# A change to a kernel

A Trainium2 kernel in raw Bass. Each change is traced through the code before it is run; then its result is given, and at the end why.

## The inputs

From the reference program:

~~~python
D_MODEL = 2048
BATCH = 1
SEQ = 256
DEPTH = 1
DEC_BATCH = 8
DEC_SEQ = 1
PAST_LEN = 1024
PAGE_SIZE = 128
N_HEADS = 8
HEAD_DIM = 64
V_DIM = 2 * HEAD_DIM
ATTN_QK = N_HEADS * 2 * HEAD_DIM
ATTN_WIDTH = N_HEADS * V_DIM
D_CONV = 1024
CONV_WIDTH = 3
D_FF = 5632
ROPE_THETA = 500000.0
ROT_DIM = HEAD_DIM // 4
Q_BLOCK = 128
LN_EPS = 1e-5
NEG_INF = -1e30
DEEPNORM_ALPHA = (2.0 * DEPTH) ** 0.25
DEEPNORM_BETA = (8.0 * DEPTH) ** -0.25
SPLIT_SIZES = (ATTN_QK, ATTN_QK, ATTN_WIDTH, D_CONV, D_CONV, D_CONV, D_MODEL, D_MODEL)
SPLIT_OFFSETS = [int(o) for o in np.cumsum(SPLIT_SIZES)[:-1]]
D_IN = int(sum(SPLIT_SIZES))
kernel_name = 'hybrid_diffattn_shortconv_macaron_deepnorm_step'
_drawn_inputs = setup_inputs
def setup_inputs(seed: int = 0) -> dict:
    key = jax.random.key(seed)
    ks = jax.random.split(key, 24)
    n_pages = PAST_LEN // PAGE_SIZE
    n_used = DEC_BATCH * n_pages
    n_pool = n_used + (n_used + 3) // 4
    def nrm(k, shape, scale):
        return jax.random.normal(k, shape, jnp.float32) * scale
    return {
        'x_prompt': nrm(ks[0], (BATCH, SEQ, D_MODEL), 1.0),
        'x_sample': nrm(ks[1], (DEC_BATCH, DEC_SEQ, D_MODEL), 1.0),
        'cache_k': nrm(ks[2], (DEPTH, n_pool, PAGE_SIZE, N_HEADS, V_DIM), 1.0),
        'cache_v': nrm(ks[3], (DEPTH, n_pool, PAGE_SIZE, N_HEADS, V_DIM), 1.0),
        'state_conv': nrm(ks[4], (DEPTH, DEC_BATCH, CONV_WIDTH - 1, D_CONV), 1.0),
        'page_table': jax.random.permutation(ks[5], n_pool)[:n_used].reshape(DEC_BATCH, n_pages).astype(jnp.int32),
        'ln_g': 1.0 + nrm(ks[6], (DEPTH, 3, D_MODEL), 0.02),
        'ln_b': nrm(ks[7], (DEPTH, 3, D_MODEL), 0.02),
        'ffn1_w_gate': nrm(ks[8], (DEPTH, D_MODEL, D_FF), D_MODEL ** -0.5),
        'ffn1_w_up': nrm(ks[9], (DEPTH, D_MODEL, D_FF), D_MODEL ** -0.5),
        'ffn1_w_down': nrm(ks[10], (DEPTH, D_FF, D_MODEL), D_FF ** -0.5 * DEEPNORM_BETA),
        'w_in': nrm(ks[11], (DEPTH, D_MODEL, D_IN), D_MODEL ** -0.5),
        'conv_w': nrm(ks[12], (DEPTH, CONV_WIDTH, D_CONV), CONV_WIDTH ** -0.5),
        'lambda_q1': nrm(ks[13], (DEPTH, HEAD_DIM), 0.1),
        'lambda_k1': nrm(ks[14], (DEPTH, HEAD_DIM), 0.1),
        'lambda_q2': nrm(ks[15], (DEPTH, HEAD_DIM), 0.1),
        'lambda_k2': nrm(ks[16], (DEPTH, HEAD_DIM), 0.1),
        'subln_g': 1.0 + nrm(ks[17], (DEPTH, V_DIM), 0.02),
        'w_attn_out': nrm(ks[18], (DEPTH, ATTN_WIDTH, D_MODEL), ATTN_WIDTH ** -0.5 * DEEPNORM_BETA),
        'w_conv_out': nrm(ks[19], (DEPTH, D_CONV, D_MODEL), D_CONV ** -0.5 * DEEPNORM_BETA),
        'w_o': nrm(ks[20], (DEPTH, D_MODEL, D_MODEL), D_MODEL ** -0.5 * DEEPNORM_BETA),
        'ffn2_w_gate': nrm(ks[21], (DEPTH, D_MODEL, D_FF), D_MODEL ** -0.5),
        'ffn2_w_up': nrm(ks[22], (DEPTH, D_MODEL, D_FF), D_MODEL ** -0.5),
        'ffn2_w_down': nrm(ks[23], (DEPTH, D_FF, D_MODEL), D_FF ** -0.5 * DEEPNORM_BETA),
    }
def setup_inputs(seed=0):
    import zlib
    import numpy as np
    out = dict(_drawn_inputs(seed))
    spreads = {}
    factors = {'lambda_q1': 7.841, 'lambda_k1': 8.0, 'lambda_q2': 7.725, 'lambda_k2': 8.0, 'subln_g': 8.0}
    for name, (base, spread) in spreads.items():
        noise = np.random.default_rng([zlib.crc32(name.encode()), seed]).standard_normal(out[name].shape)
        drawn = base * np.exp(spread * noise) if base else spread * noise
        out[name] = __import__('jax').numpy.asarray(drawn.astype(out[name].dtype))
    for name, factor in factors.items():
        out[name] = (out[name] * factor).astype(out[name].dtype)
    return out
~~~

## The kernel

This version passes the check below. Parts that the changes do not touch are left out, as marked.

~~~python
import itertools
from contextlib import ExitStack, contextmanager
import numpy as np
import concourse.bass as bass
from concourse import mybir
ALU = mybir.AluOpType
ACT = mybir.ActivationFunctionType
F32 = mybir.dt.float32
F32R = mybir.dt.float32r
I32 = mybir.dt.int32
AX = mybir.AxisListType.X
P = 128
D = 2048
T = 256
B = 8
N = T + B
F = 5632
HEADS, HD, VD = 8, 64, 128
DC = 1024
PAGE, PAGES = 128, 8
DT, FT, AT = D // P, F // P, DC // P
KC, MC = 2, 4
RING = 4
LEAD = 3
WARM = 10
WC = MC * P
ALPHA = 2.0 ** 0.25
# ... lines 28 to 38 stand in the diff
ROT = 8
SLOTS = PAGES + 1
PT = 2
PAGE_SLOTS = 9
SEQS = 4
GROUPS = B // SEQS
HEAD_STATS = 22
LATE = DT - MC
# ... lines 47 to 52 left out
    def add(self, by=1):
# ... lines 54 to 80 left out
def program(nc, a, out):
    with ExitStack() as ctx:
        def sem(name):
            return ctx.enter_context(nc.semaphore(name))
# ... lines 85 to 94 left out
        TILE = N * 4
# ... lines 96 to 99 left out
        y_norm = at("y_norm", [P, DT, N], F32, x_at + DT * TILE)
# ... lines 101 to 103 left out
        ident = at("ident", [P, P])
        ones = at("ones", [P, P])
# ... lines 106 to 116 left out
        pick = at("pick", [P, GROUPS, HEADS, SEQS])
# ... lines 118 to 120 left out
        one_sum = at("one_sum", [P, N])
        sq_sum = at("sq_sum", [P, N])
# ... lines 123 to 125 left out
        mean_sq = at("mean_sq", [P, N])
        rstd = at("rstd", [P, N])
        two_sum = at("two_sum", [P, KC, N], F32, mean_at)
        eps = at("eps", [P, 2])
# ... lines 130 to 154 left out
        s_sums = at("s_sums", [P, DC], F32, area)
# ... lines 156 to 161 left out
        o_all = z_q
# ... lines 163 to 200 left out
        o_new = at("o_new", [P, HEADS, B], F32, ln_at + 1536)
# ... lines 202 to 209 left out
        ps = ctx.enter_context(nc.psum_tensor("ps", [P, 8, 512], F32))
# ... lines 211 to 226 left out
        out_of = [sem("out_of_banks0"), sem("out_of_banks1")]
# ... lines 228 to 231 left out
        dve_step = sem("dve_step")
# ... lines 233 to 236 left out
        ln_first_sum = sem("ln_first_sum")
        ln_shifted = sem("ln_shifted")
        ln_squared = sem("ln_squared")
        ln_partial = sem("ln_partial")
# ... lines 241 to 246 stand in the diff
        ln_scaled = sem("ln_scaled")
        ln_out = sem("ln_out")
        y_from_act = sem("y_from_act")
        y_from_dve = sem("y_from_dve")
        y_from_pool = sem("y_from_pool")
        ln_mean_copied = sem("ln_mean_copied")
# ... lines 253 to 306 left out
        seqs_out = sem("seqs_out")
# ... lines 308 to 321 left out
        q_scratch = nc.dram_tensor("q_scratch", [B, DC], F32, kind="Internal").ap()
        block = ctx.enter_context(nc.Block())
        K_CH, H_CH, A_CH = DT // KC, FT // KC, AT // KC
        FFN_PAIRS = F // WC
        OUT_PAIRS = D // WC // 2
        C_PAIRS = 3 * DC // (2 * WC)
        G_PAIRS = 2 * D // (2 * WC)
        CONSTS, MADE = 16 * 7, 13
        SHIFT_AFTER, SUMS_AFTER = 1, 1
        RAW_STEPS = DT + 2
        PAIRS_EARLY = PAIRS - 1
        PANELS = []
        for name, w, col, count, chunks in (
                ("k", "w_in", DC, 2, K_CH), ("v", "w_in", 2 * DC, 2, K_CH), ("c", "w_in", 3 * DC, 6, K_CH),
                ("conv_gate", "w_in", 6 * DC + D, 4, K_CH), ("conv_out", "w_conv_out", 0, 4, A_CH),
                ("attn_gate", "w_in", 6 * DC, 4, K_CH)):
            for i in range(count):
# ... lines 339 to 345 stand in the diff
        K_MULT = [9 + 3 * j // 2 if j < 50 else 84 + 19 * (j - 50) // 10 for j in range(PAGES_K)]
        SOFTMAX = [K_MULT[PAGES_K // 2 - 1] + 2, K_MULT[-1] + 2]
        SOFTMAX_BANKS = (7, 6), (4, 5)
        NEW_TOKEN = 12, 10
        V_STEP = 72, 78, 88, 94, 100, 107, 113, 120, 123, 127, 131, 134, 137, 140, 144, 147
        SUMS_OUT = [V_STEP[PAGES * (g + 1) - 1] for g in range(GROUPS)]
# ... lines 352 to 354 left out
        NORMED = (0, 1, 2), (3, 4), (5, 6, 7)
        NORM = [HEAD[heads[-1]] + VALUES + 5 for heads in NORMED]
# ... lines 357 to 372 left out
        def _(sp):
# ... lines 374 to 379 left out
            def x_pair(i):
                two = slice(KC * i, KC * (i + 1))
# ... lines 382 to 419 left out
            def pages(x):
                for i, (_, kind, n_) in enumerate(PAGE_ORDER):
# ... lines 422 to 429 left out
                    if i >= PAGE_SLOTS:
                        _, was, m = PAGE_ORDER[i - PAGE_SLOTS]
                        if was == "k":
                            sp.wait_ge(k_free, m + 1)
                        else:
                            sp.wait_ge(v_free, m // SEQS + 1)
# ... lines 436 to 451 left out
            for i in range(PAIRS - 2):
                two = slice(KC * i, KC * (i + 1))
                if KC * i in POOL_SHIFTS:
                    sp.wait_ge(y_from_pool, KC)
# ... lines 456 to 462 stand in the diff
            sp.wait_ge(conv_stored, 16 * 2)
        @block.gpsimd
        def _(pool):
            nc.gpsimd.memset(ones[:], 1.0).then_inc(made, 1)
            nc.gpsimd.memset(ident[:], 0.0).then_inc(made, 1)
            nc.gpsimd.memset(mask[:], 0.0).then_inc(made, 1)
            nc.gpsimd.memset(eps[:, 0:1], LN_EPS / ALPHA ** 2).then_inc(made, 1)
            nc.gpsimd.memset(eps[:, 1:2], LN_EPS).then_inc(made, 1)
            nc.gpsimd.memset(pick[:], 0.0).then_inc(made, 1)
            pool.wait_ge(made, 6)
            nc.gpsimd.affine_select(out=ident[:], in_=ident[:], compare_op=ALU.not_equal, fill=1.0, base=0,
# ... lines 474 to 477 left out
            for g in range(GROUPS):
                for part in range(2):
                    if part == 1:
                        pool.wait_ge(made, 10 + 2 * g)
                    nc.gpsimd.affine_select(out=pick[:, g], in_=pick[:, g], compare_op=ALU.not_equal, fill=1.0,
# ... lines 483 to 519 left out
            for i in POOL_CENTRES:
                two = y[:, KC * i:KC * (i + 1)]
# ... lines 522 to 528 left out
        def _(pe):
            n = Count()
            uses = [Count(), Count()]
# ... lines 532 to 543 left out
            def panel_chunk(banks, hi, lo, c, chunks, ready=None, first_bank=None, last_bank=None):
                pe.wait_ge(w_lo_ready, n.add() + RING)
                s = (n.n - 1) % RING
                if c == 0 and ready is not None:
                    for k in range(KC):
                        pe.wait_ge(*ready(k))
                        for m in range(MC):
                            if k == 0:
                                bank_free(banks, m, first_bank, last_bank)
                            mm = products(banks, s, m, k, hi, lo, k, False)
# ... lines 554 to 557 left out
                for m in range(MC):
                    if c == 0:
                        bank_free(banks, m, first_bank, last_bank)
                    for k in range(KC):
                        kt = c * KC + k
                        mm = products(banks, s, m, k, hi, lo, kt, kt == chunks * KC - 1)
# ... lines 564 to 574 left out
            def side_by_side(hi, lo, chunks, ready):
                for k in range(KC):
                    for s in range(2):
# ... lines 578 to 582 left out
                        for m in range(MC):
                            if k == 0:
                                bank_free(s, m, None, None)
                            mm = products(s, s, m, k, hi, lo, k, False)
# ... lines 587 to 591 left out
            def panel_by_tile(banks, hi, lo, chunks):
# ... lines 593 to 598 left out
                for m in range(MC):
                    for c, s in zip((chunks - 2, chunks - 1), slots):
                        for k in range(KC):
                            kt = c * KC + k
                            mm = products(banks, s, m, k, hi, lo, kt, kt == chunks * KC - 1)
# ... lines 604 to 616 left out
            def first_panels(k):
                for banks, c in itertools.product(range(2), range(K_CH)):
# ... lines 619 to 623 left out
                    for m in range(MC):
# ... lines 625 to 627 left out
                        for kk in range(KC):
# ... lines 629 to 633 left out
                            mm = nc.tensor.matmul(acc, wl, hi, start=False, stop=(kt == DT - 1))
                        if m == MC - 1:
                            mm.then_inc(w_used, 1)
                        elif c == K_CH - 1:
                            mm.then_inc(tile_done, 1)
                    if banks == 0 and c == SUMS_AFTER:
                        pe.wait_ge(ln_partial, 2 * k)
                        pe.wait_ge(out_of[1], uses[1](MC))
                        all_features(MC, one_sum[:], True, True).then_inc(ln_sums, 1)
                        all_features(MC + 1, sq_sum[:], True, True).then_inc(ln_sums, 1)
# ... lines 644 to 651 left out
                done = 1 + FFN_PAIRS * (k - 1)
                out_and_norm(norm, h_hi, h_lo, H_CH, ready=lambda kt: (h_ready, done + kt // MC + 1))
            def banks_free():
                for banks in range(2):
# ... lines 656 to 661 stand in the diff
                        pe.wait_ge(ln_first, k)
                        all_features(0, one_sum[:], True, True).then_inc(ln_first_sum, 1)
                panel(0, hi, lo, chunks, ready=ready)
                panel(1, hi, lo, chunks, after=first_tiles)
                panel(0, hi, lo, chunks, first_bank=(ln_shifted, 3 * k - 2))
                if k < NORMS:
                    panel(1, hi, lo, chunks)
                    return
# ... lines 670 to 681 stand in the diff
                                             z[:, t, j * P:(j + 1) * P], ident[:])
                mm.then_inc(turned, 1)
            def to_rows():
                nc.tensor.transpose(ps[0:ROWS, 4, 0:P], s_cols[:], ident[:]).then_inc(turned, 1)
            pe.sem_inc(w_used, RING)
            for banks in range(2):
                pe.sem_inc(out_of[banks], MC)
            pe.wait_ge(made, 1)
            for _ in range(WARM):
                nc.tensor.matmul(ps[:, 2 * MC - 1, 0:P], ones[:], ones[:], start=True, stop=True)
            ffn(1, 0, 1)
            first_panels(1)
            def prompt_scores(h):
# ... lines 695 to 699 left out
                if h > NORMED[0][-1]:
                    pe.wait_ge(o_turned, sum(h > heads[-1] for heads in NORMED))
                    pe.wait_ge(o_new_ready, sum(x + new < HEAD[h] for x, new in zip(SOFTMAX, NEW_TOKEN)))
                for c in range(2):
                    q, k = z_q[c * HD:(c + 1) * HD, h], z_k[c * HD:(c + 1) * HD, h]
                    nc.tensor.matmul(ps[:, 4 + c, 0:P], q[:, 0:P], k[:, 0:P], start=True, stop=True)
                    mm = nc.tensor.matmul(ps[:, 4 + c, P:3 * P], q[:, P:T], k[:, 0:T], start=True, stop=True)
                mm.then_inc(sc_done, 1)
            def turn_attention(h):
                pe.wait_ge(at_ready, h + 1)
                for b in range(3):
                    mm = nc.tensor.transpose(ps[:, 4, b * P:(b + 1) * P], attn[:, b], ident[:])
# ... lines 712 to 718 left out
            def turn_out(i):
                pe.wait_ge(o_normed, i + 1)
                for k in range(len(NORMED[i]) * PT):
                    mm = nc.tensor.transpose(ps[:, 4 + k // 4, (k % 4) * P:(k % 4 + 1) * P],
                                             o_tok[:, k // PT, k % PT], ident[:])
                mm.then_inc(o_kept, 1)
            def page_values(step):
# ... lines 726 to 731 left out
                for half in range(2):
                    for k in range(SEQS):
                        at_page = PAD * (1 - g) + (k * SLOTS + j) * 2 * HEADS
                        rows = slice(k * P // SEQS, (k + 1) * P // SEQS)
                        mm = nc.tensor.matmul(ps[rows, 6 + half], s_flat[:, at_page:at_page + P // SEQS].bitcast(F32),
# ... lines 737 to 739 left out
            def middle(x):
# ... lines 741 to 766 left out
                for g in range(GROUPS):
                    turn, sums = SOFTMAX_BANKS[g]
                    if x == SOFTMAX[g] - 1:
# ... lines 770 to 772 left out
                        nc.tensor.transpose(ps[0:64, turn, 0:P], s_max[:], ident[:]).then_inc(ss_turned, 1)
                    if x == SOFTMAX[g] + 1:
                        pe.wait_ge(ss_diag, g + 1)
                        nc.tensor.matmul(ps[:, turn, 0:64], ones[0:64], s_diag[:], start=True, stop=True).then_inc(ss_bcast, 1)
                    if x == SOFTMAX[g] + 7:
                        pe.wait_ge(ss_sums, g + 1)
                        nc.tensor.matmul(ps[:, sums, 0:64], ones[:], s_max[:], start=True, stop=True).then_inc(ss_den, 1)
                    if x == SOFTMAX[g] + NEW_TOKEN[g]:
                        pe.wait_ge(ss_attn, g + 1)
                        nc.tensor.matmul(ps[:, sums, 0:SEQS * HEADS], ones[:], s_attn(g)[:, :, PAGES], start=True, stop=True
# ... lines 783 to 788 left out
                        if step == PAGES:
                            pe.wait_ge(ss_split, 2)
                            pe.wait_ge(sums_kept, 1)
                        page_values(step)
# ... lines 793 to 800 stand in the diff
                    nc.tensor.matmul(ps[:, 7, 0:B * HEADS], ones[:], o_sqs[:], start=True, stop=True).then_inc(os_sumsq, 1)
            x = 0
            for name, i, _, _, chunks in PANELS:
                if name == "conv_out" and i == 0:
                    pe.wait_ge(yc_ready, 2)
                hi, lo = (yc_hi, yc_lo) if name == "conv_out" else (x_hi, x_lo)
                for c in range(chunks):
                    panel_chunk(0, hi, lo, c, chunks, ready=x_split(DT) if x < K_CH else None)
# ... lines 809 to 812 left out
            ffn(2, 2 * DT, 3)
        @block.scalar
        def _(sc):
# ... lines 816 to 835 left out
            def first_chunks():
                for k in range(KC):
                    for s in range(2):
# ... lines 839 to 845 left out
                        if s == 0:
                            sc.wait_ge(x_in_first if k == 0 else x_in[0], 16)
                            nc.scalar.activation(x_hi[:, k], y_norm[:, k], ACT.Copy
                                                 ).then_inc(x_hi_first if k == 0 else x_hi_ready, 1)
            def hi_pair(k, i):
                if k == 0:
                    two = slice(KC * i, KC * (i + 1))
                    sc.wait_ge(x_in[i], 16)
                    nc.scalar.activation(x_hi[:, two], y_norm[:, two], ACT.Copy).then_inc(x_hi_ready, 1)
                    return
                for t in range(KC * i, KC * (i + 1)):
                    sc.wait_ge(ln_scaled, (k - 1) * DT + t + 1)
# ... lines 858 to 864 stand in the diff
                    split_hi(2)
                    hi_pair(0, i)
                split_hi(3)
            def raw_tiles(k, tiles):
                for t in tiles:
                    nc.scalar.activation(raw[:, raw_slot(t, 0), 0:N], y[:, t], ACT.Copy,
                                         scale=ln_g[:, k - 1, t:t + 1]).then_inc(raw_hi_ready, 1)
            def first_panel_out(banks, func, dst):
                for m in range(MC):
                    sc.wait_ge(first_scaled, scaled.add())
                    nc.scalar.activation(dst[:, m], dst[:, m], func, bias=first_wg[:, banks, m, 1:2]).then_inc(first_out, 1)
# ... lines 876 to 879 left out
            def up_out(i, before, chunks):
                split_hi(before)
                at_.skip_panel(1, chunks)
                h_high(i, (out_of[1], out_n[1]()))
# ... lines 884 to 910 left out
            def out_and_norm(k, chunks):
# ... lines 912 to 932 left out
                for m in range(MC):
                    sc.wait_ge(out_of[1], out_n[1](m + 1 - MC))
                    square(slice(DT - MC + m, DT - MC + m + 1))
                if k < NORMS:
                    split_hi(1)
                    nc.scalar.activation(late_columns(0), late_gb(k), ACT.Copy).then_inc(raw_hi_ready, 1)
                    raw_tiles(k, range(LATE, DT))
                    split_hi(1)
                    sc.wait_ge(ln_mean, k)
                    nc.scalar.activation(mean_sq[:], mean[:], ACT.Square).then_inc(ln_mean_sq, 1)
                    split_hi(1)
                    sc.wait_ge(ln_var, k)
                    nc.scalar.activation(rstd[:], sq_sum[:], ACT.Sqrt, bias=eps[:, 0:1]).then_inc(ln_std, 1)
                    split_hi(1)
                    for i in range(PAIRS_EARLY):
                        hi_pair(k, i)
# ... lines 949 to 952 left out
                                first_panel_out(0, ACT.Identity, z_q)
                            else:
                                first_panel_out(0, ACT.Silu, first_gu[:, 0])
                            split_hi(1)
# ... lines 957 to 966 stand in the diff
                                         scale=ln_g[:, k - 1, t:t + 1]).then_inc(y_from_act, 1)
                two = slice(DT - 2 * KC, DT - KC)
                sc.wait_ge(y_from_act, len(ACT_SHIFTS))
                sc.wait_ge(y_from_dve, 1)
                sc.dma_start(out["y_t"].rearrange("(t p) n -> p t n", p=P)[:, two], y_norm[:, two]).then_inc(y_stored, 16)
            def tokens(dst, bank):
                k = tokens.n = tokens.n + 1
                sc.wait_ge(turned, k)
                nc.scalar.activation(dst, ps[:, bank:bank + 2].rearrange("p b n -> p (b n)"), ACT.Copy).then_inc(tok_ready, 1)
# ... lines 976 to 978 left out
                nc.scalar.activation(dst, ps[0:ROWS, 4, 0:P], ACT.Copy).then_inc(tok_ready, 1)
            tokens.n = 0
            for k in range(KC):
                sc.dma_start(y_norm[:, k], a["x_t"][:, k]).then_inc(x_in_first if k == 0 else x_in[0], 16)
# ... lines 983 to 988 stand in the diff
            def prompt_exp(h):
                sc.wait_ge(sc_max, h + 1)
                for part in range(2):
                    for c in range(2):
                        blocks = prob[:, c, 0:1] if part == 0 else prob[:, c, 1:3]
                        i = 2 * part + c
                        nc.scalar.activation(blocks, blocks, ACT.Exp, bias=stats[:, h, 4 + i:5 + i],
# ... lines 996 to 1000 left out
            def prompt_out(h):
                i = next(i for i, heads in enumerate(NORMED) if h in heads)
# ... lines 1003 to 1005 left out
                for part in range(2):
                    o = ps[:, 5, part * VD:(part + 1) * VD]
# ... lines 1008 to 1035 left out
            for x in range(LEAD, MIDDLE + LEAD):
# ... lines 1037 to 1105 left out
                for half in range(2):
                    if x == CONV + 20 + half:
                        sc.wait_ge(conv_done, half + 1)
                        four = slice(MC * half, MC * (half + 1))
                        nc.scalar.activation(yc_hi[:, four], conv_o[:, four], ACT.Copy).then_inc(conv_hi, 1)
                if x == SUMS_OUT[0] + LEAD + 1:
# ... lines 1112 to 1115 left out
                    nc.scalar.activation(s_sums[:], ps[:, 6:8].rearrange("p c n -> p (c n)"), ACT.Copy,
                                         scale=group_rows[:, 0:1]).then_inc(sums_kept, 1)
# ... lines 1118 to 1120 left out
                if x == BY_HEAD + 7:
                    sc.wait_ge(os_sumsq, 1)
                    nc.scalar.activation(o_sqs[:], ps[:, 7, 0:B * HEADS], ACT.Sqrt,
                                         bias=eps[:, 1:2], scale=1.0 / VD).then_inc(os_std, 1)
# ... lines 1125 to 1133 left out
            with loop(sc, OUT_PAIRS, *at_.steps(A_CH), (panels_m, 2)) as i:
                for banks in range(2):
# ... lines 1136 to 1138 left out
                    four = bass.ds(i * 8 + MC * banks, MC)
# ... lines 1140 to 1144 left out
        def _(v):
# ... lines 1146 to 1150 left out
            def then(ins):
                ins.then_inc(dve_step, 1)
                v.wait_ge(dve_step, own.add())
# ... lines 1154 to 1182 left out
            def over_tiles(x, tiles):
                return x.rearrange("p (a n) -> p a n", a=1).broadcast_to([P, tiles, N])
# ... lines 1185 to 1190 left out
            def centre(i):
                two = y[:, KC * i:KC * (i + 1)]
# ... lines 1193 to 1197 left out
            def first_chunks():
                for k in range(KC):
                    for s in range(2):
# ... lines 1201 to 1207 left out
                        if s == 0:
                            v.wait_ge(x_hi_first if k == 0 else x_hi_ready, 1)
                            V.tensor_tensor(x_lo[:, k], y_norm[:, k], x_hi[:, k].bitcast(F32),
                                            ALU.subtract).then_inc(x_ready, 1)
            def lo_pair(k, i):
                if k == 0:
                    two = slice(KC * i, KC * (i + 1))
                    v.wait_ge(x_hi_ready, i + 1)
                    V.tensor_tensor(x_lo[:, two], y_norm[:, two], x_hi[:, two].bitcast(F32),
                                    ALU.subtract).then_inc(x_ready, KC)
                    return
                for t in range(KC * i, KC * (i + 1)):
                    v.wait_ge(ln_out, (k - 1) * DT + t + 1)
                    V.scalar_tensor_tensor(x_lo[:, t], y_norm[:, t], ln_b[:, k - 1, t:t + 1], x_hi[:, t].bitcast(F32),
                                           ALU.add, ALU.subtract).then_inc(x_ready, 1)
            def constants():
# ... lines 1224 to 1227 left out
                                    ALU.mult).then_inc(lam_prod_ready, 1)
                for g in range(GROUPS):
                    V.tensor_reduce(group_rows[:, g:g + 1], pick[:, g].rearrange("p h s -> p (h s)"), AX, ALU.add
                                    ).then_inc(rows_ready, 1)
# ... lines 1232 to 1238 stand in the diff
                    split_lo(2)
                split_lo(2)
            def raw_tiles(k, tiles):
                for t in tiles:
                    v.wait_ge(raw_hi_ready, RAW_STEPS * (k - 1) + t + (2 if t < LATE else 3))
                    V.scalar_tensor_tensor(raw[:, raw_slot(t, 1), 0:N], y[:, t], ln_g[:, k - 1, t:t + 1],
                                           raw[:, raw_slot(t, 0), 0:N].bitcast(F32), ALU.mult, ALU.subtract).then_inc(raw_ready, 1)
            def norm_and_apply(k, chunks, factor):
                residual_panel(1, chunks, 3 * MC, factor)
                v.wait_ge(out_of[1], out_n[1]())
                sum_four(one_sum, y, 3 * MC).then_inc(ln_partial, 1)
                v.wait_ge(ln_partial, 2 * k - 1)
                v.wait_ge(ln_squared, 7 * k)
                sum_four(sq_sum, y_norm, 3 * MC).then_inc(ln_partial, 1)
                split_lo(2)
                v.wait_ge(ln_sums, 2 * k)
                V.tensor_scalar(mean[:], ps[:, MC, 0:N], 1.0 / D, None, ALU.mult).then_inc(ln_mean, 1)
                v.wait_ge(raw_hi_ready, RAW_STEPS * (k - 1) + LATE + 2)
                V.tensor_tensor(late_columns(1), late_gb(k), late_columns(0).bitcast(F32), ALU.subtract).then_inc(raw_ready, 1)
                raw_tiles(k, range(LATE, LATE + KC))
                v.wait_ge(ln_mean_sq, k)
                V.scalar_tensor_tensor(sq_sum[:], ps[:, MC + 1, 0:N], 1.0 / D, mean_sq[:], ALU.mult,
                                       ALU.subtract).then_inc(ln_var, 1)
# ... lines 1262 to 1294 left out
            def out_and_norm(k, chunks, factor):
# ... lines 1296 to 1318 left out
                for p in range(1, 3):
# ... lines 1320 to 1323 left out
                    then(sum_four(one_sum, y, MC * p))
# ... lines 1325 to 1327 left out
                    v.wait_ge(ln_squared, 7 * k - 6 + p)
                    then(sum_four(sq_sum, y_norm, MC * p))
# ... lines 1330 to 1337 left out
                def add_squares(m, signal=None):
                    v.wait_ge(ln_squared, 7 * k - 3 + m)
                    ins = V.tensor_tensor(sq_sum[:], sq_sum[:], y_norm[:, DT - MC + m], ALU.add)
                    if signal is None:
                        then(ins)
                    else:
# ... lines 1344 to 1349 stand in the diff
                    if m < MC - 2:
# ... lines 1351 to 1379 stand in the diff
                    V.tensor_scalar(y_norm[:, t], y_norm[:, t], ln_g[:, k - 1, t:t + 1], ln_b[:, k - 1, t:t + 1],
                                    ALU.mult, ALU.add).then_inc(y_from_dve, 1)
            def ffn_pair(i, chunks):
                at_.skip_panel(0, chunks)
                up_out(i, 2 * K_CH - chunks, lambda m: (out_of[0], out_n[0](m + 1 - MC)))
            def up_out(i, chunks, gate):
                for m in range(MC):
                    v.wait_ge(*gate(m))
                    wait_tile(m, chunks)
                    V.tensor_tensor(hid[:, m], hid[:, m], ps[:, MC + m, 0:N], ALU.mult).then_inc(out_of[1], 1)
# ... lines 1390 to 1392 left out
            def h_low(i):
                v.wait_ge(h_hi_ready, panels_h.add())
                V.tensor_tensor(h_lo[:, bass.ds(i * MC, MC)], hid[:],
                                h_hi[:, bass.ds(i * MC, MC)].bitcast(F32), ALU.subtract).then_inc(h_ready, 1)
# ... lines 1397 to 1444 left out
            def rope_sample(rows):
                x = rows.rearrange("p (g d) -> p g d", d=HD)
                x1, x2 = x[:, :, 0:ROT], x[:, :, ROT:2 * ROT]
                cos, sin = (rope_cs[:, f].rearrange("p (a r) -> p a r", a=1).broadcast_to([ROWS, 2, ROT]) for f in range(2))
# ... lines 1449 to 1452 left out
                V.tensor_tensor(x1, rope_t[:, 0], rope_t[:, 1], ALU.subtract)
                V.tensor_tensor(x2, rope_t[:, 2], rope_t[:, 3], ALU.add).then_inc(s_roped, 1)
            def rope_prompt():
                for f in range(2):
                    ins = V.tensor_tensor(rot_t[:, f], rot[:], rot_cs[:, f].rearrange("p (a n) -> p a n", a=1)
                                          .broadcast_to([P, 2, T]), ALU.mult)
                then(ins)
                V.tensor_tensor(rot[:, 0], rot_t[:, 0, 0], rot_t[:, 1, 1], ALU.subtract)
                V.tensor_tensor(rot[:, 1], rot_t[:, 0, 1], rot_t[:, 1, 0], ALU.add).then_inc(roped, 1)
# ... lines 1462 to 1467 stand in the diff
            split_lo(1)
            first_means(1, z_q[:, MC:AT], first_scaled)
            def prompt_max(h):
                v.wait_ge(sc_done, h + 1)
                if h >= 1:
                    v.wait_ge(at_ready, h)
                then(V.scalar_tensor_tensor(prob[:].rearrange("p c b k -> p c (b k)"), ps[:, 4:6, 0:3 * P], SCALE,
                                            mask[:].rearrange("p (a b) k -> p a (b k)", a=1).broadcast_to([P, 2, 3 * P]),
# ... lines 1476 to 1480 left out
            def prompt_attn(h):
# ... lines 1482 to 1484 left out
                sums = stats[:, h, 8:12].rearrange("p (i c) -> p i c", c=2)
# ... lines 1486 to 1488 left out
                for i, b in ((0, slice(0, 1)), (1, slice(1, 3))):
                    ins = V.scalar_tensor_tensor(attn[:, b].rearrange("p b k -> p (b k)"),
# ... lines 1491 to 1494 left out
            def head_norm(i):
                heads = slice(NORMED[i][0], NORMED[i][-1] + 1)
                v.wait_ge(o_std, i + 1)
                rstd = stats[:, heads, 20:22]
# ... lines 1499 to 1518 left out
            def softmax(x, g):
                first = SOFTMAX[g]
                turn, sums = SOFTMAX_BANKS[g]
# ... lines 1522 to 1560 left out
            def conv(x):
                taps = [conv_state[:, :, :, 0], conv_state[:, :, :, 1], u[:, :, T:N]]
                for half in range(2):
                    four = slice(MC * half, MC * (half + 1))
# ... lines 1565 to 1569 left out
                    if x == CONV + 5 + 2 * half:
                        for t in range(MC * half, MC * (half + 1)):
                            ins = V.tensor_scalar(conv_o[:, t, 0:T], u[:, t, 0:T], conv_w[:, 2, t:t + 1], None, ALU.mult)
                        then(ins)
                    for back in (1, 2):
                        if x == CONV + 5 + 4 * back + 2 * half:
                            for t in range(MC * half, MC * (half + 1)):
                                ins = V.scalar_tensor_tensor(conv_o[:, t, back:T], u[:, t, 0:T - back], conv_w[:, 2 - back, t:t + 1],
# ... lines 1578 to 1586 left out
                if x == CONV + 2:
                    V.tensor_copy(conv_new[:, :, :, 0], conv_state[:, :, :, 1]).then_inc(conv_new_ready, 1)
                    V.tensor_copy(conv_new[:, :, :, 1], u[:, :, T:N]).then_inc(conv_new_ready, 1)
                    for j in range(3):
                        ins = V.tensor_tensor(conv_t[:, j], taps[j],
# ... lines 1592 to 1607 left out
            for x in range(LEAD, MIDDLE + LEAD):
# ... lines 1609 to 1643 left out
                if x == V_TURN + 7:
# ... lines 1645 to 1654 left out
                for g in range(GROUPS):
                    softmax(x, g)
                conv(x)
                if x == SUMS_OUT[1] + LEAD + 1:
                    v.wait_ge(v_free, 2 * PAGES)
                    v.wait_ge(sums_kept, 1)
                    V.scalar_tensor_tensor(s_sums[:], ps[:, 6:8].rearrange("p c n -> p (c n)"), group_rows[:, 1:2], s_sums[:],
                                           ALU.mult, ALU.add).then_inc(sums_ready, 1)
# ... lines 1663 to 1670 stand in the diff
                    V.scalar_tensor_tensor(o_all[:, :, T:N], o_all[:, :, T:N], subln[:],
                                           o_sqs[:].rearrange("p (h b) -> p h b", b=B), ALU.mult, ALU.mult).then_inc(o_scaled, 1)
                t = (x - (MIDDLE + LEAD - A_CH)) * KC
                if t >= 0:
                    v.wait_ge(o_hi_ready, t // KC + 1)
                    V.tensor_tensor(o_lo[:, t:t + KC], o_all[:, t:t + KC], o_hi[:, t:t + KC].bitcast(F32),
                                    ALU.subtract).then_inc(o_split, 1)
            panels_m = Count()
            with loop(v, OUT_PAIRS, *at_.steps(A_CH), (panels_m, 2)) as i:
                for banks in range(2):
                    split_lo(A_CH - 1)
                    for m in range(MC):
                        wait_tile(m, A_CH)
                        g = sig_attn[:, bass.ds(i * 8 + (MC * banks + m), 1)].rearrange("p a n -> p (a n)")
                        V.tensor_tensor(g, g, ps[:, 4 * banks + m, 0:N], ALU.mult).then_inc(out_of[banks], 1)
                        out_n[banks].add()
                    v.wait_ge(out_of[banks], out_n[banks]())
                    four = bass.ds(i * 8 + MC * banks, MC)
                    V.tensor_tensor(sig_conv[:, four], sig_conv[:, four], sig_attn[:, four], ALU.add).then_inc(m_sum, 1)
                    split_lo(1)
                    v.wait_ge(m_hi_ready, panels_m.add())
                    V.tensor_tensor(m_lo[:, four], sig_conv[:, four], m_hi[:, four].bitcast(F32), ALU.subtract).then_inc(m_ready, 1)
# ... lines 1693 to 1697 left out
    both = np.stack([np.cos(ang), np.sin(ang)]).astype(np.float32)
# ... lines 1699 to 1704 left out
def kernel(**inputs):
# ... lines 1706 to 1732 left out
    heads = (HEADS, VD)
# ... lines 1734 to 1738 left out
~~~

## The check

Each version is built for the chip and then run in the instruction-level simulator with its race detector on. The run must end, and the outputs must be finite and agree with the reference within bounds. A version can fail by a data race, a semaphore race, a deadlock, NaN or inf, wrong values, a read of memory that it has not written, or a refusal by the build. The simulator fills memory that was never written with NaN and refuses most reads of bytes that still belong to an earlier tile.

## Change 1, to the kernel above

~~~diff
--- before.py
+++ after.py
@@ -28,11 +28,12 @@
 LN_EPS = 1e-5
 NORMS = 3
 PAIRS = DT // KC
+POOL_CENTRES = (1, 3, 4, 5, 6)
+BLOCKS, BLOCK, QUARTER = 3, 88, 32
+ACT_SHIFTS = (0, 1, 2, 3, 4, 5, 6, 7, 8, 9, 12, 14)
+POOL_SHIFTS = (10, 11)
+DVE_SHIFTS = (13, 15)
 ROWS = B * AT
-POOL_CENTRES = (2, 3, 4, 5, 6, 7)
-ACT_SHIFTS = (0, 1, 2, 3, 4, 5, 6, 7, 8, 9, 12)
-POOL_SHIFTS = (10, 11)
-DVE_SHIFTS = (13, 14, 15)
 LAMBDA_INIT = 0.8 - 0.6
 SCALE = HD ** -0.5
 NEG = -1e30
@@ -241,6 +242,8 @@
         ln_sums = sem("ln_sums")
         ln_mean = sem("ln_mean")
         ln_mean_sq = sem("ln_mean_sq")
+        ln_inverse = sem("ln_inverse")
+        ln_spread = sem("ln_spread")
         ln_centred = sem("ln_centred")
         ln_var = sem("ln_var")
         ln_std = sem("ln_std")
@@ -339,7 +342,7 @@
                 PANELS.append((name, i, w, col + i * WC, chunks))
         MIDDLE = sum(chunks for *_, chunks in PANELS)
         CHUNKS_BEFORE = FFN_PAIRS * 2 * K_CH + 2 * OUT_PAIRS * H_CH + 2 * K_CH
-        Q_TURN, K_TURN, V_TURN, LAMBDA_SUM = 2, 2 * K_CH, 4 * K_CH + 2, 11
+        Q_TURN, K_TURN, V_TURN, LAMBDA_SUM = 2, 2 * K_CH, 4 * K_CH + 2, 2 * K_CH
         Q_ROPE, K_ROPE, ROT_BACK = 17, 26, 4 * 16
         LATE_STORES = 149
         PAGES_K, STEP_PAGES = B * PAGES, SEQS
@@ -456,7 +459,8 @@
                 else:
                     sp.wait_ge(y_from_act, KC * (i + 1))
                 sp.dma_start(y_out[:, two], y_norm[:, two]).then_inc(y_stored, 16)
-            sp.wait_ge(y_from_dve, 3)
+            sp.wait_ge(y_from_act, len(ACT_SHIFTS))
+            sp.wait_ge(y_from_dve, 2)
             sp.dma_start(y_out[:, DT - KC:DT], y_norm[:, DT - KC:DT]).then_inc(y_stored, 16)
             sp.wait_ge(y_stored, 16 * PAIRS)
             sp.wait_ge(kv_stored, 16 * 2)
@@ -656,6 +660,11 @@
                     pe.wait_ge(out_of[banks], uses[banks](MC))
             def all_features(bank, x, start, stop):
                 return nc.tensor.matmul(ps[:, bank, 0:N], ones[:], x, start=start, stop=stop)
+            def by_block(bank, x, start, stop):
+                for j in range(BLOCKS):
+                    mm = nc.tensor.matmul(ps[QUARTER * j:QUARTER * (j + 1), bank, 0:BLOCK], ones[:, 0:QUARTER],
+                                          x[:, BLOCK * j:BLOCK * (j + 1)], start=start, stop=stop, skip_group_check=True)
+                return mm
             def out_and_norm(k, hi, lo, chunks, ready=None):
                 def first_tiles(c):
                     if c == SHIFT_AFTER:
@@ -670,12 +679,21 @@
                 panel_by_tile(1, hi, lo, chunks)
                 pe.wait_ge(ln_partial, 2 * k - 1)
                 all_features(0, one_sum[:], True, False)
+                by_block(1, one_sum[:], True, False)
+                pe.wait_ge(ln_squared, 7 * k - 1)
+                by_block(2, y_norm[:, DT - 2], True, False)
+                pe.wait_ge(out_of[1], uses[1](MC))
+                by_block(1, y[:, DT - 1], False, True).then_inc(ln_sums, 1)
                 pe.wait_ge(ln_partial, 2 * k)
-                all_features(1, sq_sum[:], True, False)
-                pe.wait_ge(out_of[1], uses[1](MC))
-                all_features(0, y[:, DT - 1], False, True).then_inc(ln_sums, 1)
+                by_block(2, sq_sum[:], False, False)
                 pe.wait_ge(ln_squared, 7 * k)
-                all_features(1, y_norm[:, DT - 1], False, True).then_inc(ln_sums, 1)
+                by_block(2, y_norm[:, DT - 1], False, True).then_inc(ln_sums, 1)
+                all_features(0, y[:, DT - 1], False, True).then_inc(ln_mean, 1)
+                pe.wait_ge(ln_inverse, 1)
+                for j in range(BLOCKS):
+                    row = slice(QUARTER * j, QUARTER * j + 1)
+                    mm = nc.tensor.matmul(ps[:, 1 + j, 0:BLOCK], ones[row], rstd[row, 0:BLOCK], start=True, stop=True)
+                mm.then_inc(ln_spread, 1)
             def to_tokens(z, j, bank):
                 for t in range(AT):
                     mm = nc.tensor.transpose(ps[:, bank + t // 4, (t % 4) * P:(t % 4 + 1) * P],
@@ -793,8 +811,8 @@
                 if x == BY_HEAD:
                     pe.wait_ge(sums_ready, 1)
                     for h in range(HEADS):
-                        mm = nc.tensor.matmul(ps[:, 6, h * B:(h + 1) * B].rearrange("p (g k) -> p g k", g=GROUPS),
-                                              s_sums[:, h * VD:(h + 1) * VD], pick[:, :, h], start=True, stop=True)
+                        at_col = (h % MC) * (P - 1)
+                        mm = nc.tensor.transpose(ps[:, 6 + h // MC, at_col:at_col + P], s_sums[:, h * VD:(h + 1) * VD], ident[:])
                     mm.then_inc(by_head, 1)
                 if x == BY_HEAD + 3:
                     pe.wait_ge(os_square, 1)
@@ -858,7 +876,6 @@
                     nc.scalar.activation(x_hi[:, t], y_norm[:, t], ACT.Identity,
                                          bias=ln_b[:, k - 1, t:t + 1]).then_inc(ln_out, 1)
             def split_with_x():
-                hi_pair(0, 1)
                 split_hi(1)
                 hi_pair(0, 2)
                 for i in range(3, PAIRS):
@@ -957,10 +974,12 @@
                     split_hi(1)
                     return
                 sc.wait_ge(ln_sums, 2 * k - 1)
-                nc.scalar.activation(mean_sq[:], ps[:, 0, 0:N], ACT.Square, scale=1.0 / D).then_inc(ln_mean_sq, 1)
+                by_row = slice(0, BLOCKS * QUARTER)
+                nc.scalar.activation(mean_sq[by_row, 0:BLOCK], ps[by_row, 1, 0:BLOCK], ACT.Square, scale=1.0 / D).then_inc(ln_mean_sq, 1)
+                sc.wait_ge(ln_var, k)
+                nc.scalar.activation(rstd[by_row, 0:BLOCK], sq_sum[by_row, 0:BLOCK], ACT.Sqrt, bias=eps[by_row, 0:1]).then_inc(ln_std, 1)
+                sc.wait_ge(ln_mean, k)
                 nc.scalar.activation(mean[:], ps[:, 0, 0:N], ACT.Copy, scale=1.0 / D).then_inc(ln_mean_copied, 1)
-                sc.wait_ge(ln_var, k)
-                nc.scalar.activation(rstd[:], sq_sum[:], ACT.Sqrt, bias=eps[:, 0:1]).then_inc(ln_std, 1)
                 for t in ACT_SHIFTS:
                     sc.wait_ge(ln_scaled, (k - 1) * DT + KC * (t // KC + 1))
                     nc.scalar.activation(y_norm[:, t], y_norm[:, t], ACT.Identity, bias=ln_b[:, k - 1, t:t + 1],
@@ -983,6 +1002,7 @@
             sc.wait_ge(made, 6)
             nc.scalar.activation(warm[:], eps[:, 1:2], ACT.Silu)
             first_chunks()
+            hi_pair(0, 1)
             split_hi(LEAD - 2)
             ffn(0, norm=1)
             at_.skip_panel(1, K_CH)
@@ -1232,7 +1252,6 @@
                 V.tensor_scalar(neg_eye[:], ident[0:ROWS, 0:ROWS], -NEG, NEG, ALU.mult, ALU.add)
                 then(V.tensor_scalar(subln[:], subln[:], 1.0 - LAMBDA_INIT, None, ALU.mult))
             def split_with_x():
-                lo_pair(0, 1)
                 split_lo(1)
                 for i in range(2, PAIRS):
                     lo_pair(0, i)
@@ -1344,6 +1363,7 @@
                         ins.then_inc(signal, 1)
                 def add_sums(m):
                     if m == MC - 1:
+                        add_squares(1, ln_partial)
                         return
                     v.wait_ge(out_of[1], out_n[1]())
                     ins = V.tensor_tensor(one_sum[:], one_sum[:], y[:, DT - MC + m], ALU.add)
@@ -1351,29 +1371,31 @@
                         then(ins)
                     else:
                         ins.then_inc(ln_partial, 1)
-                    if m > 0:
-                        add_squares(m - 1)
-                    if m == MC - 2:
-                        add_squares(m, ln_partial)
+                    if m == 1:
+                        add_squares(0)
                 residual_panel(1, chunks, 3 * MC, factor, after=add_sums)
                 v.wait_ge(ln_sums, 2 * k)
                 v.wait_ge(ln_mean_sq, k)
-                V.scalar_tensor_tensor(sq_sum[:], ps[:, 1, 0:N], 1.0 / D, mean_sq[:], ALU.mult,
-                                       ALU.subtract).then_inc(ln_var, 1)
+                by_row = slice(0, BLOCKS * QUARTER)
+                V.scalar_tensor_tensor(sq_sum[by_row, 0:BLOCK], ps[by_row, 2, 0:BLOCK], 1.0 / D, mean_sq[by_row, 0:BLOCK],
+                                       ALU.mult, ALU.subtract).then_inc(ln_var, 1)
                 def centre_last(i):
                     two = y[:, KC * i:KC * (i + 1)]
                     then(V.scalar_tensor_tensor(two, over_tiles(ps[:, 0, 0:N], KC), -1.0 / D, two, ALU.mult, ALU.add))
+                v.wait_ge(ln_std, k)
+                V.reciprocal(rstd[by_row, 0:BLOCK], rstd[by_row, 0:BLOCK]).then_inc(ln_inverse, 1)
                 v.wait_ge(ln_mean_copied, 1)
                 centre_last(0)
-                v.wait_ge(ln_std, k)
-                then(V.reciprocal(ps[:, 2, 0:N], rstd[:]))
+                v.wait_ge(ln_spread, 1)
                 for i in range(PAIRS):
                     two = slice(KC * i, KC * (i + 1))
                     if i in POOL_CENTRES:
                         v.wait_ge(ln_centred, POOL_CENTRES.index(i) + 1)
                     elif i > 0:
                         centre_last(i)
-                    V.tensor_tensor(y_norm[:, two], y[:, two], over_tiles(ps[:, 2, 0:N], KC),
+                    V.tensor_tensor(y_norm[:, two].rearrange("p a (j n) -> p a j n", n=BLOCK),
+                                    y[:, two].rearrange("p a (j n) -> p a j n", n=BLOCK),
+                                    ps[:, 1:1 + BLOCKS, 0:BLOCK].rearrange("p (a j) n -> p a j n", a=1).broadcast_to([P, KC, BLOCKS, BLOCK]),
                                     ALU.mult).then_inc(ln_scaled, KC)
                 v.wait_ge(ln_scaled, k * DT)
                 for t in DVE_SHIFTS:
@@ -1462,6 +1484,7 @@
             v.sem_inc(w_lo_ready, RING)
             v.sem_inc(h_ready, 1)
             first_chunks()
+            lo_pair(0, 1)
             split_lo(LEAD - 2)
             ffn(0, norm=1)
             first_panel_out(1, z_q[:, MC:AT])
@@ -1663,8 +1686,16 @@
                 if x == BY_HEAD + LEAD + 1:
                     v.wait_ge(by_head, 1)
                     v.wait_ge(o_new_ready, 2)
-                    V.tensor_tensor(o_all[:, :, T:N], ps[:, 6, 0:HEADS * B].rearrange("p (h b) -> p h b", b=B), o_new[:],
-                                    ALU.add).then_inc(seqs_out, 1)
+                    for half in range(2):
+                        for four in range(2):
+                            heads = slice(MC * four, MC * (four + 1))
+                            sums = ps[:, 6 + four].rearrange("p (h k g x s) -> p x s h g k", h=MC, k=SEQS, g=GROUPS, x=2)[:, half, MC * four]
+                            o = o_all[:, heads, T:N].rearrange("p h (g k) -> p h g k", k=SEQS)
+                            also = o_new[:, heads].rearrange("p h (g k) -> p h g k", k=SEQS) if half == 0 else o
+                            ins = V.tensor_tensor(o, sums, also, ALU.add)
+                        if half == 0:
+                            then(ins)
+                    ins.then_inc(seqs_out, 1)
                 if x == BY_HEAD + 8:
                     v.wait_ge(os_std, 1)
                     then(V.reciprocal(o_sqs[:], o_sqs[:]))
~~~

### Trace

1. Hunks in order.
- Constants: `POOL_CENTRES` loses 2 and 7, gains 1; `BLOCKS, BLOCK, QUARTER = 3, 88, 32`; tile 14 moves from `DVE_SHIFTS` to `ACT_SHIFTS`.
- New semaphores `ln_inverse`, `ln_spread`.
- `LAMBDA_SUM` 11 becomes 16.
- SP: last store waits `y_from_act` 12, `y_from_dve` 2.
- PE: `by_block` writes `ps[32j:32j+32, bank, 0:88]`.
- PE last norm: banks 0, 1, 2 for sums, banks 1 to 3 for the spread `rstd`; increments `ln_mean`, `ln_spread`.
- PE `BY_HEAD`: eight transposes into banks 6 and 7 at `at_col`.
- ACT: `hi_pair(0, 1)` leaves `split_with_x`.
- ACT last norm: 96 partitions by 88 columns; new wait on `ln_mean`.
- ACT: `hi_pair(0, 1)` after `first_chunks()`.
- DVE: `lo_pair(0, 1)` leaves `split_with_x`.
- DVE `add_sums`: two `add_squares` calls instead of three.
- DVE last norm: blockwise variance, reciprocal in SBUF, scale from banks 1 to 3.
- DVE: `lo_pair(0, 1)` after `first_chunks()`.
- DVE `BY_HEAD`: four adds from banks 6 and 7 into `o_all`.

2. Shift counts. ACT shifts 12 tiles, DVE 2, Pool 2: 16 tiles. SP's last pair (14, 15) needs ACT's twelfth and DVE's second, as waited. ACT's own store of pair (12, 13) waits `y_from_act` 12 and `y_from_dve` 1, which is tile 13. SP's waits `KC * (i + 1)` for i = 0 to 4 cover tiles 0 to 9, still first in ACT's list.

3. Centring. DVE centres pairs 0, 2, 7; Pool 1, 3, 4, 5, 6; `ln_centred` waits are 1 to 5. Pool's wait lines are left out.

4. Do two open groups clash in PSUM? The Trainium skill, "PSUM — Partial Sum Buffer", states that `first_mm` clears bits over the bank on the quadrants written, and that groups in different quadrants of one bank are independent. Each `by_block` j owns one quadrant. Banks 0, 1 and 2 hold one start per quadrant. Outputs start at partitions 0, 32, 64, the column tile positions; fp32, 88 columns.

5. Sums, k = 3. Squares of tiles 12 to 15 bring `ln_squared` to 18, 19, 20, 21. `add_squares(0)` waits 18 and `add_squares(1)` waits 19. PE adds tile 14 after 20, `sq_sum` after `ln_partial` 6, tile 15 after 21. All four tiles enter once. `one_sum` holds tiles up to 14 at `ln_partial` 5 and PE adds `y[:, 15]` to banks 1 and 0. `ln_partial` rises to 5 at m = 2 and to 6 at m = 3, both from DVE in order. No cycle: ACT's square of tile 13 needs only `out_of[1]` for m = 1.

6. Statistics chain. `ln_sums` 5 leads to ACT's `mean_sq`; `ln_sums` 6 and `ln_mean_sq` 3 lead to DVE writing `sq_sum`, after PE's read of it (matmuls complete in program order). Then `ln_var` 3, Sqrt, `ln_std` 3, reciprocal, `ln_inverse` 1. `ln_mean` stands at 2 from DVE and PE lifts it to 3 after bank 0 is complete, so ACT's copy is ordered. DVE reads bank 0 only after `ln_mean_copied`, so ACT and DVE do not meet on it.

7. Spread. PE overwrites bank 1 after `ln_inverse`, which follows ACT's read of bank 1 through `ln_mean_sq` and DVE's read of bank 2 through `ln_var` and `ln_std`. Bank 3 last held panel 0, released before `ln_partial` 5 in DVE order. The three row-tile matmuls use partitions 0, 32, 64 and three separate banks, so row tiles share no bank. Block j of `rstd` sits at row 32j, and DVE's view maps bank 1 + j to columns 88j onward. DVE waits `ln_spread` 1 before reading.

8. Moved x pair. `hi_pair(0, 1)` waits `x_in[1]`, lifts `x_hi_ready` to 2; `lo_pair(0, 1)` waits for 2. The order of `x_hi_ready` increments on ACT is unchanged. The pair now precedes `split_hi(LEAD - 2)`; it depends only on a DMA. The use of `LAMBDA_SUM` is left out.

9. The transposes at `BY_HEAD`. `at_col = (h % MC) * (P - 1)` gives 0, 127, 254, 381 for h % 4 = 0 to 3. Each writes 128 columns: 0–127, 127–254, 254–381, 381–508. Neighbours overlap by one column, the later overwriting, and columns 509 to 511 of banks 6 and 7 are not written by these transposes. Source row r of head slot a lands at column 127a + r.

10. The reader. The view `(h k g x s)` has h = 4, k = 4, g = 2, x = 2, so s = 512 / 64 = 8. Column = 128h + 32k + 16g + 8x + s, with s = `MC * four` = 0 or 4. Against step 9, for h = a: r = 128a + 32k + 16g + 8x + 4·four − 127a = 32k + 16g + 8x + (a + 4·four). The last term equals the head number 0 to 7. So the pitch of 127 is a skew that picks the diagonal, the row of the head whose values were transposed. This fits `page_values`: rows are 32 per sequence k, with 16 (`2 * HEADS`) per page slot, shifted by group.

11. Does the overlap or the gap touch a read? The overwritten column is r = 127 for a = 0, 1, 2. Row 127 means k = 3, g = 1, x = 1, head 7, wanted only for a = 3 in bank 7: column 381 + 127 = 508, the last written, intact. By the view: 384 + 96 + 16 + 8 + 4 = 508. The largest column read is 508, so 509 to 511 are never read. Column 127 holds r = 0 of a = 1, which is never read either. The old code summed via `pick`, whose pattern lines are left out; the x = 0 and x = 1 halves are added here, and the order of x and s within 16 rows rests on `s_flat` lines that are left out.

12. Is the output start legal? These are fp32 transposes, and the starts 508, 1016, 1524 bytes are multiples of 4. The pairing rule of that PSUM page concerns 1- and 2-byte elements only. Each output lies within one bank. The overlapping writes are on one engine, one row tile, landing in issue order; the Trainium skill does not say how the race detector treats that overlap, which remains a risk.

13. Bank 7 is new at `BY_HEAD`. Before: PE waits `sums_ready` 1, raised by DVE's read of banks 6:8, itself after `sums_kept`. After: DVE now reads bank 7 at `BY_HEAD + 4`, and PE writes `ps[:, 7, 0:64]` after `os_square` 1. The square is of the `o_all` sample columns and so follows `seqs_out`; its producing lines are left out. `seqs_out` sits on the last of the four adds, which reads bank 7, on DVE's FIFO queue.

14. DVE adds. Half 0 writes heads 0–3 and 4–7; `then(ins)` on the second add precedes half 1, which reads both in place. Each add has one PSUM input and 4-dimensional patterns of shape [128, 4, 2, 4] on all operands, with b = g·4 + k as before.

15. Weighing. No printed line yields a certain fault: counts, banks and the skewed indices agree. The riskiest new access is DVE's read of banks 6 and 7 through the skewed view, closed by `v.wait_ge(by_head, 1)` and the arithmetic of steps 10 and 11. Remaining risks are a build refusal of the tiled matmuls, the one-column overlap, and Pool's unseen waits. The forecast is a pass.

Verdict before the run: it passes the check (chance of passing: 70 in 100).

### Result

The version passed the check. It also gave the right result on a Trainium2 chip.

## Why change 1 passed

A near version failed with a data race:

~~~text
PsumBankConflict: PSUM bank conflict (core 0): DVE READ(ps) and the earlier Activation READ(ps) both use PSUM bank 0, partitions 0-31, and nothing orders them: the earlier instruction is Activation instruction #1164 and engine DVE is only synchronized with Activation instructions through #1163.
Prior Instruction I-18656 : ACT Activation wait:S[ln_mean]>=3 out=[dt.float32@mean_74_set:[[264, 128], [1, 264]]] in=[dt.float32@ps_set:[[4096, 128], [1, 264]], 0, 0.00048828125, 0] func=ActivationFunctionType.Copy  update:S[ln_mean_copied]++1
[cut]
~~~

From that version to this one:

~~~diff
--- before.py
+++ after.py
@@ -1385,5 +1385,5 @@
                 v.wait_ge(ln_std, k)
                 V.reciprocal(rstd[by_row, 0:BLOCK], rstd[by_row, 0:BLOCK]).then_inc(ln_inverse, 1)
-                v.wait_ge(ln_mean, k)
+                v.wait_ge(ln_mean_copied, 1)
                 centre_last(0)
                 v.wait_ge(ln_spread, 1)
~~~

The tightest place is PSUM bank 0 in the last norm. PE finishes the feature sums there and raises `ln_mean`. Two engines then read the bank: ACT copies `ps[:, 0, 0:N]` into `mean` and raises `ln_mean_copied`, and DVE reads the same bank in `centre_last`.

The change moved ACT's copy behind the Sqrt, so DVE's wait on `ln_std` no longer covers it. In the kernel before the change the same `v.wait_ge(ln_mean_copied, 1)` protected these reads, and this version keeps it ahead of `centre_last(0)`.

The near version had `v.wait_ge(ln_mean, k)` there. With k = 3, ACT and DVE are released by the same PE increment and nothing orders them. The message shows this: the prior instruction I-18656 waits `ln_mean>=3`, writes `mean`, updates `ln_mean_copied`, and is Activation #1164, while DVE is synchronized only through #1163, likely the Sqrt that raises `ln_std`. The DVE instruction is cut from the message; it is likely the read in `centre_last(0)`.

The deciding rule is in the Trainium skill, "PSUM — Partial Sum Buffer": two engines on one bank and quadrant at once collide, read against read included, and colliding readers mostly get wrong data. The message agrees with the page. No chip run of the near version is shown.

The trace in hindsight. Step 6 decided it: DVE reads bank 0 only after `ln_mean_copied`, the line the near version lacked. Step 15 ranked the skewed read of banks 6 and 7 as riskiest; the near version's fault lay in bank 0 instead. The columns of steps 9 to 11 recount: starts 0, 127, 254, 381, last read 508.

Steps 3, 8, 11 and 13 rested on left-out lines: Pool's waits, the use of `LAMBDA_SUM`, the `s_flat` row order, the source of `os_square`. The pass settles the build's acceptance of the tiled matmuls and the race detector's acceptance of the one-column overlap; the chip run gave right values with both.

To carry over. When a change moves an ACT or DVE read of a PSUM bank, list every other engine that reads that bank and quadrant, and check that one reader is ordered after the other's completion, as here by the wait on `ln_mean_copied`. A shared wait on the producing matmul orders neither reader against the other.
